# A change to a kernel

A Trainium2 kernel in raw Bass. Each change is traced through the code before it is run; then its result is given, and at the end why.

## The inputs

From the reference program:

~~~python
D_MODEL = 1024
BATCH = 1
SEQ = 256
DEPTH = 2
N_META = 16
N_MIXERS = 2
RMS_EPS = 1e-6
MLA_HEADS = 8
QK_NOPE = 128
QK_ROPE = 64
V_HEAD = 128
Q_LORA = 384
KV_LORA = 256
MLA_WIDTH = MLA_HEADS * V_HEAD
ROPE_BASE = 10000.0
Q_BLOCK = 128
MASK_VALUE = -1e30
LRU_WIDTH = 1024
LRU_BLOCKS = 4
LRU_BLOCK = LRU_WIDTH // LRU_BLOCKS
CONV_WIDTH = 4
LRU_C = 8.0
N_HEADS = 8
HEAD_DIM = 128
N_KV_HEADS = 2
ROPE_FRACTION_DIV = 4
ROPE_THETA = 500000.0
IDX_HEADS = 8
IDX_DIM = 64
TOPK_MAX = 256
CONF_WIDTH = D_MODEL
CONF_KERNEL = 31
SC_WIDTH = D_MODEL
SC_KERNEL = 3
FFN_DIM = 2816
FFN_KERNEL = 3
N_BRANCH = 3
NORM_EPS = 1e-6
Q_COLS = N_HEADS * HEAD_DIM
KV_COLS = N_KV_HEADS * HEAD_DIM
IQ_COLS = IDX_HEADS * IDX_DIM
IK_COLS = IDX_DIM
IW_COLS = IDX_HEADS
A_COLS = 2 * CONF_WIDTH
C_COLS = 3 * SC_WIDTH
G_COLS = N_BRANCH * D_MODEL
_IN_SIZES = (Q_COLS, KV_COLS, KV_COLS, IQ_COLS, IK_COLS, IW_COLS, A_COLS, C_COLS, G_COLS)
N_IN = sum(_IN_SIZES)
DEPTH_3 = 1
RET_HEADS = 4
def setup_inputs(seed=0):
    out = dict(first_inputs(seed))
    for name, value in second_inputs(seed + 1).items():
        if name != "x":
            out[name + "_2"] = value
    for name, value in third_inputs(seed + 2).items():
        if name != "x":
            out[name + "_3"] = value
    return out
def setup_inputs(seed=0):
    import zlib
    import numpy as np
    out = dict(_drawn_inputs(seed))
    spreads = {}
    factors = {'a_norm_g': 6.054,
     'a_q_norm_g': 8.0,
     'a_kv_norm_g': 8.0,
     'b_norm_g': 4.168,
     'b_b_rg': 8.0,
     'b_b_ig': 7.77,
     'q_norm_g_2': 5.581,
     'k_norm_g_2': 5.243,
     'conf_conv_b_2': 4.467,
     'conf_ln_b_2': 8.0,
     'ffn_conv_b_2': 4.617,
     'norm1_w_3': 6.365,
     'q_norm_w_3': 8.0,
     'k_norm_w_3': 8.0,
     'norm2_w_3': 5.666}
    for name, (base, spread) in spreads.items():
        noise = np.random.default_rng([zlib.crc32(name.encode()), seed]).standard_normal(out[name].shape)
        drawn = base * np.exp(spread * noise) if base else spread * noise
        out[name] = __import__('jax').numpy.asarray(drawn.astype(out[name].dtype))
    for name, factor in factors.items():
        out[name] = (out[name] * factor).astype(out[name].dtype)
    return out
~~~

## The kernel

This version passes the check below. Parts that the changes do not touch are left out, as marked.

~~~python
from collections import defaultdict
from contextlib import ExitStack, contextmanager
import numpy as np
import concourse.bass as bass
from concourse import mybir
F32 = mybir.dt.float32
ACT = mybir.ActivationFunctionType
ALU = mybir.AluOpType
AX = mybir.AxisListType
P = 128
D = 1024
ND = D // P
S = 256
# ... lines 14 to 24 left out
def columns(w, cols, nk0=0, nk=None):
    k = w.shape[0] // P
    nk = nk or k
    return w.reshape(k, P, w.shape[1])[nk0:nk0 + nk][:, :, cols].transpose(1, 0, 2)
# ... lines 29 to 34 left out
def evens(w, col):
    return quarters(w, col, range(0, w.shape[0] // P, 2), 1)
def stream_plan():
    out = []
    def add(stage, weight, layer=0, **kw):
        out.append((stage, weight, layer, kw))
    def pl(stage, weight, layer, its, per, nk, cols_of, part=None):
        add(stage, weight, layer, its=its, n=per, size=nk * len(cols_of(0, 0)),
            part=part or (lambda w, it, q: columns(w, cols_of(it, q))))
# ... lines 44 to 46 left out
        add(stage, weight, layer, its=its, n=per, size=2048, part=lambda w, it, q: evens(w, col(it, q)))
# ... lines 48 to 68 left out
    for l in range(2):
# ... lines 70 to 75 left out
        pl(n + "iq", "w_in_2", l, 1, 2, 8, seq(iqo))
        pl(n + "ik", "w_in_2", l, 1, 1, 8, lambda it, q: span(iko, 72))
# ... lines 78 to 86 left out
        fast(n + "attn", "w_attn_out_2", l, 3, 1, lambda it, q: 256 * it + 256)
# ... lines 88 to 119 left out
FAST = [f"L{l}.{part}" for l in range(2) for part in ("a", "attn", "o", "up", "down")]
# ... lines 121 to 144 left out
    at = 0
# ... lines 146 to 150 left out
def pack_params(inputs):
    cols = []
    for name, n in SPEC:
# ... lines 154 to 163 left out
        else:
            k, c = v.shape
            cols.append(v.reshape(k, c // P, P).transpose(2, 1, 0).reshape(P, -1))
        assert cols[-1].shape[1] == n, name
# ... lines 168 to 171 left out
def rope_table(T, dim, rot, base, reps):
    half = rot // 2
    pos = np.arange(T, dtype=np.float32)
    inv = np.power(np.float32(base), -np.arange(0, rot, 2, dtype=np.float32) / np.float32(rot)).astype(np.float32)
    ang = (pos[:, None] * inv[None, :]).T
    c, s = np.ones((dim, T), np.float32), np.zeros((dim, T), np.float32)
    c[:half] = c[half:rot] = np.cos(ang)
    s[:half], s[half:rot] = -np.sin(ang), np.sin(ang)
    swap = np.zeros((dim, dim), np.float32)
    for i in range(half):
        swap[i, i + half] = swap[i + half, i] = 1
    for i in range(rot, dim):
        swap[i, i] = 1
    return np.tile(c, (reps, 1)), np.tile(s, (reps, 1)), np.kron(np.eye(reps, dtype=np.float32), swap)
CONST = {}
def constants():
    parts, at = [], 0
    def add(name, a):
        nonlocal at
        a = np.asarray(a, np.float32).reshape(P, -1)
        CONST[name] = (at, a.shape[1])
        at += a.shape[1]
        parts.append(a)
    add("ident", np.eye(P))
    add("ones", np.ones((P, P)))
    one, at_row = np.zeros((2, P, 32)), np.arange(P)
    one[0, :, 16], one[1, at_row, 16 + at_row // 64] = 1, 1
    add("pick", one[0])
    add("pick64", one[1])
    add("dup", np.concatenate([np.kron(np.ones((1, 2)), np.eye(64))] * 2, 0))
    for name, args in (("mla", (TA, ROPE, ROPE, 10000.0, 2)), ("attn", (S, 128, 32, 500000.0, 1)),
                       ("idx", (S, 64, 16, 500000.0, 2)), ("ret", (S, 128, 128, 10000.0, 1))):
# ... lines 204 to 210 stand in the diff
    causal = np.where(k <= q, 0.0, NEG)
    add("mask0", causal[0:128, 0:128])
    add("mask1", causal[128:256, 0:256])
    add("mask2", causal[256:384, 0:TA])
    lg = np.log1p(-np.exp2(-5.0 - np.arange(4, dtype=np.float32)))
    n, m = np.arange(S)[None, :], np.arange(S)[:, None]
    for h in range(4):
        d = np.where(n >= m, np.exp(np.maximum(n - m, 0) * np.float64(lg[h])), 0.0)
        add(f"decay{h}.0", d[0:128, :])
        add(f"decay{h}.1", d[128:256, 128:256])
    return np.ascontiguousarray(np.concatenate(parts, 1))
CONSTANTS = constants()
class Counts:
    def __init__(self):
        self.events = {}
        self.turns = {}
        self.banks = {}
        self.known = False
# ... lines 229 to 233 left out
class Engine:
# ... lines 235 to 238 left out
    def value(self, sem, n, back=0):
        if self.loop is None:
            return n
        per = self.counts.turns.get((self.name, self.loop[0]), {}).get(sem, 0)
        return n if per == 0 else self.loop[1] * per + n
    def done(self, sem, event=None):
        self.count[sem] += 1
        if event is not None:
            turns = self.loop[2] if self.loop else 1
            per = self.counts.turns.get((self.name, self.loop[0]), {}).get(sem, 0) if self.loop else 0
            self.counts.events[event] = (sem, self.count[sem], per, turns, self.loop[0] if self.loop else None)
        return self.sems[sem], 1
    def step(self, event=None):
        return self.done(self.name + "_step", event)
    def at(self, event):
        sem, n, per, turns, loop = self.counts.event(event)
        if self.loop and loop == self.loop[0]:
            return self.sems[sem], (n if per == 0 else self.loop[1] * per + n)
        return self.sems[sem], n + per * (turns - 1)
    def at_turn(self, event, turn):
        sem, n, per, turns, loop = self.counts.event(event)
        return self.sems[sem], n + per * turn
    def at_turn_before(self, event):
        sem, n, per, turns, loop = self.counts.event(event)
        assert n > per or not self.counts.known, event
        return self.sems[sem], (self.loop[1] * per + (n - per) if per else n)
    def last(self, before=0):
        sem = self.name + "_step"
        return self.sems[sem], self.value(sem, self.count[sem] - before)
# ... lines 268 to 280 left out
    def frees(self, key, event=None):
# ... lines 282 to 294 left out
        before = self.value(what, self.count[what])
# ... lines 296 to 299 left out
        self.before = before
# ... lines 301 to 312 left out
def write_program(nc, wstream, params, consts, tokens, out, counts):
# ... lines 314 to 316 left out
    with ExitStack() as ctx:
        def sb(name, shape):
            return ctx.enter_context(nc.sbuf_tensor(name, shape, F32))
        def sem(name):
            return ctx.enter_context(nc.semaphore(name))
        ring = sb("ring", [P, 2, SLOT])
        cst = sb("cst", [P, CONSTANTS.shape[1]])
# ... lines 324 to 332 left out
        decay = sb("decay", [P, 8 * 8])
        zero = sb("zero", [P, 4])
        gains_f = decay[:, 56:64]
        ARENA = 31000
        arena = sb("arena", [P, ARENA])
        at = [0]
        def area(n, t):
            a = at[0]
            at[0] += n * t
            assert at[0] <= ARENA, at[0]
            return arena[:, a:a + n * t].rearrange("p (n t) -> p n t", t=t)
        psum = [ctx.enter_context(nc.psum_tensor(f"bank{b}", [P, 512], F32)) for b in range(8)]
        def C(name, rows=slice(0, P)):
            a, n = CONST[name]
            return cst[rows, a:a + n]
        def G(name, j):
            return par[:, bass.ds(PARAMS[name] + j, 1)]
        names = ["act_step", "dve_step", "pool_step", "main_done", "side_done",
# ... lines 351 to 356 stand in the diff
        FIRST = 2 * P
        gate, th = area(8, TA), area(8, TA)
        up = area(8, TA + 3)
        in_b = at[0]
        lat, latn = area(5, TA), area(5, TA)
        kr0, kr = area(1, TA), area(2, TA)
        qn, qr0, qr, kn = area(9, TA), area(4, TA), area(5, TA), area(8, TA)
        vv = area(3, D)
        probt = area(2, 512)
        prob1 = area(6, 3 * P)
        y1 = area(8, TA)
        xg_a = y1
        at[0] = in_b
        uc, tr, ti, aa, ty, hs, yb = (area(8, TA) for _ in range(7))
        xg_b = hs
        at[0] = 0
        cp, ac = area(8, S + CK - 1), area(8, S)
        sg = area(24, S)
        qk0, qk = area(10, S), area(10, S)
        v2 = area(2, 2 * P)
        iq0, iq, ik0, ik = area(4, S), area(4, S), area(1, S), area(1, S)
# ... lines 378 to 388 left out
        xg_l, xg_f = ya, qk0[:, 0:ND, :]
# ... lines 390 to 393 left out
        sum_ya_l, sum_mg_l = sums_of(arena[:, 0:16 * P]), sums_of(flat(qk)[:, 0:16 * P])
        mixed = {"h_res": flat(h_res[:, :, :])[:, 0:SLOT], "ya": flat(ya), "mg": flat(mg),
                 "iq": arena[:, 8 * (2 * S + CK - 1) + 24 * S + 20 * S + 4 * P:][:, 0:SLOT]}
        sum_down_l = sums_of(arena[:, 8 * (2 * S + CK - 1) + 24 * S:][:, 0:44 * P])
        at[0] = 0
# ... lines 399 to 420 left out
        for L in ("L0", "L1"):
            sums_at.update({(L, "x"): sum_x_l, (L, "ya"): sum_ya_l, (L, "mg"): sum_mg_l, (L, "up"): sum_up_l})
        for r, ks in enumerate(DOWN_PAIRS):
            for L, where in (("L0", sum_down_l), ("L1", sum_down_l), ("C", sum_down_c)):
# ... lines 425 to 433 left out
        def home_of(block):
            first = slot_of((*block[:2], 0, 0))
            if slot_of(block) == first:
                return "h_res"
            return "c" if block[0] == "C" else {"a": "ya", "attn": "iq", "o": "iq", "up": "mg", "down": "mg"}[block[1]]
        def mixed_of(block):
            return mixed[home_of(block)][:, 0:4 * pairs_of(block) * P]
        def before_in_home(block):
            same = [b for b in fast_blocks[:fast_blocks.index(block)] if home_of(b) == home_of(block)]
            return same[-1] if same else None
        block = ctx.enter_context(nc.Block())
        TILES = {S: ((0, P), (P, P)), TA: ((0, P), (P, P), (2 * P, META))}
        QT = [(0, 128, 128), (128, 128, 256), (256, 16, TA)]
        down_rows = [(0, 8), (8, 8), (16, 6)]
        LN_G, LN_B = "conf_ln_g_2", "conf_ln_b_2"
        def inverse(key, T=S):
            return tmp[:, {"NKV": 0, "NQ": 2, "N3": 2}.get(key, 1), 0:T]
        def causal_heads(e, pe, mm, L, heads, q, k, v, block_of, beside=None, pair=False, ends=True):
            pr = probs3 if L == "C." else probs
# ... lines 453 to 459 stand in the diff
                mm(b, slice(0, P), slice(0, P), q(h)[:, 0:P], k(h)[:, 0:P])
                mm(b, slice(0, P), slice(P, P + S), q(h)[:, P:S], k(h)).then_inc(*e.side_done((L + "s", h)))
            def turned(h):
                pe.wait_ge(*e.at((L + "p", h)))
                b = e.take("side", (L + "pt", h))
                pe.wait_ge(*e.emptied((L + "pt", h)))
                for c in range(3):
                    ins = mm(b, slice(0, P), slice(P * c, P * c + P), pr[:, h % 2, P * c:P * c + P], C("ident"),
                             transpose=True)
                ins.then_inc(*e.side_done((L + "pt", h)))
            def output(h):
                rows = slice(0, P)
                pe.wait_ge(*e.at((L + "pts", h)))
                for event in ([(("C", "mv", 1, 0), part) for part in ("c11", "c12", "c22")] if pair else [(L + "v2",)]):
                    pe.wait_ge(*e.at(event))
                b = e.take("side", (L + "o", h))
                pe.wait_ge(*e.emptied((L + "o", h)))
                mm(b, rows, slice(0, S), v(h, 0), pts[:, h % 2, 0:S], True, False)
                mm(b, rows, slice(P, S), v(h, 1), pts[:, h % 2, S:S + P],
                   False, True).then_inc(*e.side_done((L + "o", h)))
            for h in range(heads + 1):
                if h < heads:
                    logits(h)
                    block_of(h)
                    turned(h)
                    if beside:
                        beside(h)
                if 1 <= h < heads or h >= 1 and ends:
                    output(h - 1)
            return output
# ... lines 490 to 536 left out
        def _(pe):
            e = Tensor("pe", pe, sems, counts)
            def mm(b, rows, cols, lhs, rhs, start=True, stop=True, transpose=False):
                o = psum[b][rows, cols]
# ... lines 541 to 543 left out
            def halves(stage, q, nk, widths, rhs, T, first=True, last=True, held=None, ready=None,
# ... lines 545 to 580 left out
            def blocks(stage, nk, rhs, T, ready=None, tiles=2, token_major=()):
                kw = next(p[3] for p in plan if p[0] == stage)
                def body(i):
                    for q in range(kw["n"]):
                        halves(stage, q, nk, [P] * tiles, rhs, T, ready=ready if q == 0 else None, token_major=q in token_major)
# ... lines 586 to 590 left out
            def out_product(stage, rhs, T, ready=None, split=None):
                for q in range(4):
                    halves(stage, q, 8, [P, P], rhs, T, ready=None if q else ready, split=None if q else split)
# ... lines 594 to 669 left out
            def unscaled(stage, keys, xg, T):
                def totals():
                    for key in keys:
                        stream_total(key, T, sq_f if key == "L0.n1" else sq)
                for q in range(2):
                    halves(stage, q, 8, [P, P], lambda k: xg[:, k, 0:T], T,
# ... lines 676 to 685 left out
            def row_spread(key, pairs, per):
                i0 = CONST["ident"][0]
                pe.wait_ge(*e.at((key, "inv")))
                for p in range(pairs):
                    b = e.take("side", (key, "spread", p))
                    pe.wait_ge(*e.emptied((key, "spread", p)))
                    for c in range(2):
                        for r in range(per):
                            row, n = i0 + per * (2 * p + c) + r, P // per
                            ins = mm(b, slice(n * r, n * r + n), slice(S * c, S * c + S),
                                     cst[:, row:row + 1].broadcast_to([P, n]), tmp[:, 0, 0:S])
# ... lines 697 to 712 left out
            def swapped(key, p, swap, src):
                b = e.take("side", (key, p))
                pe.wait_ge(*e.emptied((key, p)))
                for c in range(2):
                    ins = mm(b, slice(0, P), slice(S * c, S * c + S), C(swap), src[:, 2 * p + c, :])
                ins.then_inc(*e.side_done((key, p)))
# ... lines 719 to 724 left out
            halves("A.lat0", 0, 8, [P, P], raw, TA, ready=[("N1", "xg", j) for j in range(ND)])
            pe.wait_ge(tables_in, 16)
            stream_total("N1", TA, sq)
            halves("A.lat1", 0, 8, [P, P], raw, TA)
            halves("A.lat2", 0, 8, [P, ROPE], raw, TA)
# ... lines 730 to 743 left out
            for j in range(4):
# ... lines 745 to 747 left out
                mm(b, slice(0, P), slice(0, TA), C("mla.swap"), qr0[:, j, :]).then_inc(*e.side_done(("qr", j)))
# ... lines 749 to 802 left out
            pe.wait_ge(*e.at(("prob1", "zero")))
# ... lines 804 to 835 left out
            for l in range(2):
                L = f"L{l}."
                unscaled(L + "a0", ["N3", "L0.n1"] if l == 0 else [L + "n1"], xg_l, S)
# ... lines 839 to 842 left out
                blocks(L + "iq", 8, x256, S)
                halves(L + "ik", 0, 8, [72], x256, S)
                pe.wait_ge(*e.at((L + "qk", "sq", 9)))
                pe.wait_ge(*e.at((F, "cp", 2)))
                row_sums(L + "qk", 10, "pick", 1)
                pe.wait_ge(*e.at((L + "ik0",)))
                b = e.take("side", (L + "ik",))
                pe.wait_ge(*e.emptied((L + "ik",)))
                mm(b, slice(0, P), slice(0, S), C("dup", slice(0, 64)), ik0[0:64, 0, :])
                mm(b, slice(0, P), slice(S, 2 * S), C("idx.dupswap", slice(0, 64)),
                   ik0[0:64, 0, :]).then_inc(*e.side_done((L + "ik",)))
                i0 = CONST["ident"][0]
                b = e.take("side", (L + "iw",))
                pe.wait_ge(*e.emptied((L + "iw",)))
                for t in range(2):
                    ins = mm(b, slice(0, P), slice(8 * t, 8 * t + 8), ik0[64:72, 0, P * t:P * t + P],
                             cst[64:72, i0 + 64:i0 + 72])
                ins.then_inc(*e.side_done((L + "iw",)))
                blocks(L + "g0", 8, x256, S)
                blocks(L + "g1a", 8, x256, S)
                row_spread(L + "qk", 5, 1)
# ... lines 864 to 879 stand in the diff
                    n = P * (t + 1)
# ... lines 881 to 892 stand in the diff
                    pe.wait_ge(*e.at(event))
                def branch_block(h):
                    if h < 4:
                        halves(L + "conf", h, 8, [P, P], lambda k: yc[:, k, :], S)
                        return
                    if h == 4:
# ... lines 899 to 905 stand in the diff
                halves(L + "o0", 0, 8, [P, P], lambda k: mg[:, k, :], S,
                       ready=[(L + "attn0", "m", 0, t) for t in range(2)] + [(F, "m", k // 2) for k in range(6)], late=2)
                fast_stage(F, "o", 3, 1, of_tokens(mg), (F, "mg"), None)
                unscaled(L + "up0", [L + "n2"], xg_f, S)
                fast_ffn(f"L{l}", hf, 4)
            unscaled("C.mqk0", ["C.n1"], xg_c, S)
            fast_stage("C", "mqk", 2, 1, of_tokens(xn), ("C", "x"), normed("C.n1"))
            fast_stage("C", "mv", 2, 1, of_tokens(xn), ("C", "x"), None, token_major=True)
            fast_stage("C", "rqk", 4, 1, of_tokens(xn), ("C", "x"), None)
            pe.wait_ge(*e.at(("C.mqk", "sq", 7)))
            row_sums("C.mqk", 8, "pick64", 2)
            values, gates = ((lambda its, part=part, tm=tm: [
                fast_block(("C", part, it, 0), ("C", part, it, 0), of_tokens(xn), ("C", "x"), token_major=tm)
                for it in its]) for part, tm in (("rv", True), ("rg", False)))
            values((0, 1))
            for p in (0, 2, 1, 3):
                for part in ("c11", "c12", "c22"):
                    pe.wait_ge(*e.at((("C", "rqk", p, 0), part)))
                swapped("C.rot", p, "ret.swap", rqk0)
# ... lines 925 to 961 left out
            output = causal_heads(e, pe, mm, "C.", 8, lambda h: mqk[64 * (h % 2):64 * (h % 2) + 64, h // 2, :],
# ... lines 963 to 965 left out
            for q in range(2):
                halves("C.moba", q, 4, [P] * 4, lambda k: mo[:, k, :], S,
# ... lines 968 to 971 left out
            halves("C.ret0", 0, 8, [P, P], lambda k: retn[:, k, :], S)
            fast_stage("C", "ret", 3, 1, of_tokens(retn), ("C", "retn"), None)
            halves("C.o0", 0, 8, [P, P], lambda k: mg3[:, k, :], S,
# ... lines 975 to 979 left out
            for r, (k0, nk) in enumerate(down_rows):
                if r == 1:
                    turned_out(2, [2])
                held = halves("C.down3", 0, nk, [P, P], lambda k: hf3[:, k0 + k, :], S,
# ... lines 984 to 986 left out
        def _(act):
# ... lines 988 to 990 left out
            def out_of(key, dst, rows=P, T=S, func=ACT.Copy, event=None, free=True, **kw):
                act.wait_ge(*e.at(("pe", key)))
                b = e.bank_of(key)
                ins = act.activation(dst, psum[b][0:rows, 0:T], func, **kw)
# ... lines 995 to 1008 left out
            def boundary(needs, key, buf, gain, xg):
                act.activation(small[:, 58:59], small[:, 62:63], ACT.Sqrt).then_inc(*e.step())
                tiles = 2 if needs[-1] == needs[-2] else 1
                for n in range(ND // tiles):
                    pair = range(tiles * n, tiles * n + tiles)
                    for j in pair:
                        act.wait_ge(*e.at(needs[j]))
                        act.activation(xg[:, j, 0:buf.shape[2]], buf[:, j, :], ACT.Copy,
                                       scale=G(gain, j)).then_inc(*e.step((key, "xg", j)))
                    for j in pair:
                        act.activation(sq[:, j, 0:buf.shape[2]], buf[:, j, :], ACT.Square).then_inc(*e.step((key, "sq", j)))
# ... lines 1020 to 1052 left out
            for g in range(2):
                if g == 1:
                    exp1(0)
                for t, (_, nq, _) in enumerate(QT):
                    if (g, t) == (0, 2):
                        act.wait_ge(*e.at(("vv", "zero")))
                    out_of(("A.v", g, t), vv[0:nq, t, 512 * g:512 * g + 512], rows=nq, T=512, event=("vv", g, t))
# ... lines 1060 to 1097 left out
            for j in range(ND):
                act.wait_ge(*e.at(("B.out", "x", j)))
                act.activation(xg_l[:, j, :], h_res[:, j, META:TA], ACT.Copy,
                               scale=gains_f[:, j:j + 1]).then_inc(*e.step(("L0.n1", "xg", j)))
                act.activation(sq[:, j, 0:S], h_res[:, j, META:TA], ACT.Square).then_inc(*e.step(("N3", "sq", j)))
                act.activation(sq_f[:, j, :], h_res[:, j, META:TA], ACT.Square,
                               scale=G("final_norm_g", j)).then_inc(*e.step(("L0.n1", "sq", j)))
            act.wait_ge(*e.at(("L0.n1", "mean")))
            act.activation(inverse("L0.n1"), inverse("L0.n1"), ACT.Sqrt, scale=1.0 / D).then_inc(*e.step(("L0.n1", "rms")))
# ... lines 1107 to 1145 left out
            for l in range(2):
# ... lines 1147 to 1155 left out
                    first_product((F, "a", it, 0))
                    first_product((F, "a", it, 1))
                    for part in ("c11", "c12", "c22"):
                        act.wait_ge(*e.at(((F, "a", it, 1), part)))
                    act.activation(flat(ac[:, 2 * it + 2:2 * it + 4, :]), flat(fo_p[1]), ACT.Tanh,
                                   scale=0.5).then_inc(*e.step((F, "ag", it)))
                with e.turns(L + "q", 2) as i:
                    for q in range(2):
                        for t in range(2):
                            j = 4 * i + 2 * q + t
                            out_of((L + "q", q, t), tile(qk0, j), event=(L + "q0", q, t))
                            act.wait_ge(*e.at((L + "q0", q, t)))
                            act.activation(tile(sq, j)[:, 0:S], tile(qk0, j), ACT.Square).then_inc(*e.step())
                for t in range(2):
                    out_of((L + "kv", 0, t), qk0[:, 8 + t, :], event=(L + "k0", t))
                    square(sq[:, 8 + t, 0:S], qk0[:, 8 + t, :], (L + "qk", "sq", 8 + t), (L + "k0", t))
                for t in range(2):
                    out_of((L + "kv", 1, t), v2[:, t, :], event=(L + "v2",))
# ... lines 1174 to 1179 stand in the diff
                b = e.bank_of((L + "qk", "sum"))
                act.activation(tmp[0:16, 0, 0:S], psum[b][0:16, 0:S], ACT.Sqrt, scale=1.0 / P,
# ... lines 1182 to 1187 stand in the diff
                for j in range(8):
                    act.wait_ge(*e.at((L + "z", j)))
                    act.activation(ac[:, j, :], yc[:, j, :], ACT.Tanh).then_inc(*e.step((L + "zt", j)))
                for c in range(2):
                    with e.turns(f"{L}cx{c}", 2) as i:
                        for q, dst in ((0, ys), (1, scp[:, :, 2:S + 2])):
                            for t in range(2):
                                out_of((f"{L}cx{c}", q, t), tile(dst, 4 * c + 2 * i + t), event=(f"{L}cx{c}", "in", q, t))
                for t in range(2):
                    n = P * (t + 1)
                    for j in range(4):
                        if (t, j) >= (0, 2):
                            act.wait_ge(*e.at((L + "score", t - (j < 2), (j + 2) % 4)))
                        act.wait_ge(*e.at(("pe", (L + "idx", t, j))))
                        b = e.bank_of((L + "idx", t, j))
                        two = psum[b][:, :].rearrange("p (r n) -> p r n", r=2)[:, :, 0:n]
                        dst = rel[:, j % 2, :].rearrange("p (r n) -> p r n", r=2)[:, :, 0:n]
                        act.activation(dst, two, ACT.Relu).then_inc(*e.frees((L + "idx", t, j), (L + "rel", t, j)))
# ... lines 1206 to 1212 left out
                for part in ("attn", "o"):
# ... lines 1214 to 1257 left out
            act.wait_ge(*e.at(("C.mqk", "zero")))
# ... lines 1259 to 1330 left out
        def _(pool):
# ... lines 1332 to 1335 left out
            pool.memset(zero[:, :], 0.0).then_inc(*e.step(("memsets",)))
            pool.memset(kr[:, :, :], 0.0).then_inc(*e.step(("kr", "zero")))
            pool.memset(qn[:, 8, :], 0.0).then_inc(*e.step(("qn", "zero")))
            pool.memset(qr[:, 4, :], 0.0).then_inc(*e.step(("qr", "zero")))
            pool.memset(vv[:, 2, :], 0.0).then_inc(*e.step(("vv", "zero")))
            for h in range(2):
                pool.memset(prob1[:, 3 * h + 2, :], 0.0).then_inc(*e.step(("prob1", "zero")))
# ... lines 1343 to 1353 left out
            pool.wait_ge(*e.at(("L0.n1", "sq", 0)))
            for j in range(1, ND - 2):
                for key, squares in (("N3", sq), ("L0.n1", sq_f)):
# ... lines 1357 to 1362 left out
            def mix(block):
# ... lines 1364 to 1371 left out
                if block[2:] == (0, 0) and block[1] in ("a", "attn", "o", "up", "mqk", "ret"):
                    pool.tensor_tensor(out=m[:, 0:size], in0=w[:, size:2 * size], in1=w[:, 0:size],
                                       op=ALU.subtract).then_inc(*e.step(("mix1", block)))
                    pool.tensor_tensor(out=m[:, size:2 * size], in0=w[:, 2 * size:3 * size], in1=w[:, size:2 * size],
                                       op=ALU.subtract).then_inc(*e.step(("mix1b", block)))
                else:
                    pool.tensor_tensor(out=m[:, 0:2 * size], in0=w[:, size:3 * size], in1=w[:, 0:2 * size],
                                       op=ALU.subtract).then_inc(*e.step(("mix1", block)))
                    e.counts.events["mix1b", block] = e.counts.events["mix1", block]
                pool.wait_ge(*e.at(("mix1b", block)))
                pool.tensor_tensor(out=m[:, 2 * size:3 * size], in0=m[:, size:2 * size], in1=w[:, 0:size],
                                   op=ALU.add).then_inc(*e.step(("mix2", block)))
                pool.wait_ge(*e.at(("mix2", block)))
                pool.tensor_tensor(out=m[:, 3 * size:4 * size], in0=w[:, 3 * size:4 * size],
                                   in1=m[:, 2 * size:3 * size], op=ALU.subtract).then_inc(*e.step(("mixed", block)))
            for L in ("L0", "L1", "C"):
                if L != "L0":
                    gather(L + ".n1", S, sq)
# ... lines 1390 to 1395 stand in the diff
        def _(dve):
            e = Engine("dve", dve, sems, counts)
            def tile(buf, j):
                return buf[:, bass.ds(j, 1), :].rearrange("p o t -> p (o t)")
            def stt(out, a, scalar, b, op0, op1):
                return dve.scalar_tensor_tensor(out=out, in0=a, scalar=scalar, in1=b, op0=op0, op1=op1)
            def invert(key, T=S):
                dve.wait_ge(*e.at((key, "rms")))
                dve.reciprocal(inverse(key, T), inverse(key, T)).then_inc(*e.step((key, "inv")))
                dve.wait_ge(*e.at((key, "inv")))
            def scaled(key, norm, dst, rows=P, T=S, event=None, free=True):
                dve.wait_ge(*e.at(("pe", key)))
                b = e.bank_of(key)
                dve.tensor_tensor(dst, psum[b][0:rows, 0:T], inverse(norm, T)[0:rows], ALU.mult).then_inc(*e.frees(key, event))
            def normed(key, xg, T=S):
                factor = inverse(key, T)
                if T == S:
                    factor = inverse_p
# ... lines 1414 to 1425 left out
            def rotate(key, out, src, name, T, event, rows=slice(0, P)):
                dve.wait_ge(*e.at(("pe", key)))
                b = e.bank_of(key)
                dve.tensor_tensor(out, src, C(name + ".cos")[:, 0:T], ALU.mult).then_inc(*e.step())
                dve.wait_ge(*e.last())
                dve.tensor_tensor(tmp[:, 3, 0:T], psum[b][:, 0:T], C(name + ".sin")[:, 0:T], ALU.mult).then_inc(*e.frees(key, (key, "sin")))
                dve.wait_ge(*e.at((key, "sin")))
# ... lines 1433 to 1445 left out
            scaled(("A.lat2", 0, 1), "N1", kr0[0:ROPE, 0, :], rows=ROPE, T=TA, event=("kr0",))
# ... lines 1447 to 1507 left out
            dve.tensor_tensor(tmp[:, 1, :], psum[b][:, 0:TA], C("mla.cos"), ALU.mult).then_inc(*e.frees(("kr", 0), ("krc",)))
            dve.wait_ge(*e.at(("pe", ("kr", 1))))
            b = e.bank_of(("kr", 1))
            dve.tensor_tensor(tmp[:, 3, :], psum[b][:, 0:TA], C("mla.sin"), ALU.mult).then_inc(*e.frees(("kr", 1), ("krs",)))
            dve.wait_ge(*e.at(("krc",)))
            dve.wait_ge(*e.at(("krs",)))
            dve.wait_ge(*e.at(("kr", "zero")))
# ... lines 1515 to 1556 left out
            dve.wait_ge(*e.at(("prob1", "zero")))
# ... lines 1558 to 1569 left out
            for j in range(ND):
                dve.tensor_scalar(up[:, j, 0:3], zero[:, 0:3], 0.0, None, ALU.mult).then_inc(*e.step())
# ... lines 1572 to 1641 left out
            dve.wait_ge(*e.at(("pe", ("L0.n1", "sum"))))
            b = e.bank_of(("L0.n1", "sum"))
            stt(inverse("L0.n1"), inverse("N3"), RMS_EPS * D, psum[b][:, 0:S], ALU.mult,
                ALU.add).then_inc(*e.frees(("L0.n1", "sum"), ("L0.n1", "mean")))
# ... lines 1646 to 1684 left out
                dve.wait_ge(*e.at((key, "rms")))
                dve.reciprocal(tmp[0:16, 0, 0:S], tmp[0:16, 0, 0:S]).then_inc(*e.step((key, "inv")))
            def spread_norm(key, pairs, gain, src, dst, event):
                for p in range(pairs):
                    dve.wait_ge(*e.at(("pe", (key, "spread", p))))
                    b = e.bank_of((key, "spread", p))
                    stt(dst[:, 2 * p:2 * p + 2, :].rearrange("p n t -> p (n t)"),
                        src[:, 2 * p:2 * p + 2, :].rearrange("p n t -> p (n t)"), G(gain(p), 0), psum[b][:, :],
                        ALU.mult, ALU.mult).then_inc(*e.frees((key, "spread", p), (event, p)))
            def rotate_pair(key, p, out, src, name, event):
                cos, sin = (C(f"{name}.{f}")[:, 0:S].unsqueeze(1).broadcast_to([P, 2, S]) for f in ("cos", "sin"))
                o = out[:, 2 * p:2 * p + 2, :]
                dve.tensor_tensor(o, src[:, 2 * p:2 * p + 2, :], cos, ALU.mult).then_inc(*e.step((key, "cos", p)))
                dve.wait_ge(*e.at(("pe", (key, p))))
                b = e.bank_of((key, p))
                dve.tensor_tensor(tmp[:, 2:4, 0:S], psum[b][:, :].rearrange("p (n t) -> p n t", t=S), sin,
                                  ALU.mult).then_inc(*e.frees((key, p), (key, "sin", p)))
                dve.wait_ge(*e.at((key, "cos", p)))
# ... lines 1703 to 1708 stand in the diff
                dve.tensor_scalar(tmp[:, 2, 0:S], psum[b][:, 0:S], 1.0 / (P * n), None, ALU.mult).then_inc(*e.frees((key, "mean"), (key, "mu")))
                dve.wait_ge(*e.at((key, "mu")))
                for j in range(n):
                    dve.tensor_tensor(of(j), of(j), tmp[:, 2, 0:S], ALU.subtract).then_inc(*e.step((key, "c", j)))
            def gated_block(stage, q, first_gate, first, gates, dst):
                for t in range(2):
                    j = 2 * q + t
                    dve.wait_ge(*e.at(("pe", (stage, q, t))))
                    b = e.bank_of((stage, q, t))
                    out = dst[:, j, :] if first else tmp[:, t, 0:S]
                    stt(out, gates[:, first_gate + j, :], 1.0, psum[b][:, 0:S], ALU.add,
                        ALU.mult).then_inc(*e.frees((stage, q, t), (stage, "y", q, t)))
                if not first:
                    for t in range(2):
                        j = 2 * q + t
                        dve.wait_ge(*e.at((stage, "y", q, t)))
                        dve.tensor_tensor(dst[:, j, :], dst[:, j, :], tmp[:, t, 0:S], ALU.add).then_inc(*e.step((stage, "m", q, t)))
            def gated(stage, first_gate, first, gates, dst):
# ... lines 1727 to 1741 left out
            def unite(key, out, cols, *after, token_major=False):
# ... lines 1743 to 1754 left out
                dve.tensor_tensor(partial[:, 1:3, :], y[:, P:3 * P].rearrange("p (n t) -> p n t", t=P),
                                  partial[:, 0:1, :].broadcast_to([P, 2, P]), ALU.add).then_inc(*e.step((key, "u34")))
                dve.wait_ge(*e.at((key, "u34")))
                dve.tensor_tensor(view[:, 1, 0, :], x[:, P:2 * P], u4, ALU.add).then_inc(*e.frees((key, "x"), (key, "c12")))
                dve.tensor_tensor(view[:, :, 1, :], y[:, 0:2 * P].rearrange("p (n t) -> p n t", t=P),
                                  partial[:, 2:3, :].broadcast_to([P, 2, P]), ALU.add).then_inc(*e.frees((key, "y"), (key, "c22")))
                for part in ("c11", "c12", "c22"):
                    dve.wait_ge(*e.at((key, part)))
            def sum_acts(sums, lo, hi, first=0):
                n = lo.shape[1]
# ... lines 1765 to 1786 left out
            for l in range(2):
# ... lines 1788 to 1817 left out
                dve.memset(tmp[:, 0, 0:S], 0.0).then_inc(*e.step((L + "qk", "zero")))
# ... lines 1819 to 1832 left out
                        dve.tensor_tensor(x_res[:, j, :], x_res[:, j, :], inverse("N3"), ALU.mult).then_inc(*e.step(("N3", "xn", j)))
                rows_inverse(L + "qk")
                dve.wait_ge(*e.at(("pe", (L + "ik",))))
                b = e.bank_of((L + "ik",))
                dve.tensor_tensor(ik[:, 0, :], psum[b][:, 0:S], C("idx.cos"), ALU.mult).then_inc(*e.step((L + "ikc",)))
                dve.tensor_tensor(tmp[:, 3, 0:S], psum[b][:, S:2 * S], C("idx.sin"), ALU.mult).then_inc(*e.frees((L + "ik",), (L + "iks",)))
                dve.wait_ge(*e.at((L + "ikc",)))
                dve.wait_ge(*e.at((L + "iks",)))
                dve.tensor_tensor(ik[:, 0, :], ik[:, 0, :], tmp[:, 3, 0:S], ALU.add).then_inc(*e.step((L + "ikr",)))
                dve.wait_ge(*e.at(("pe", (L + "iw",))))
                b = e.bank_of((L + "iw",))
                dve.tensor_scalar(small[:, 32:48], psum[b][:, 0:16], 8 ** -0.5 * 64 ** -0.5, None, ALU.mult).then_inc(*e.frees((L + "iw",), (L + "iws",)))
                spread_norm(L + "qk", 5, lambda p: g("q_norm_g_2" if p < 4 else "k_norm_g_2"), qk0, qk0, L + "qkn")
                centred(L + "ln", 8, lambda j: ac[:, j, :])
                dve.wait_ge(*e.at((L + "ln", "rms")))
                dve.reciprocal(sq[:, 0, 0:S], sq[:, 0, 0:S]).then_inc(*e.step((L + "ln", "inv")))
                dve.wait_ge(*e.at((L + "ln", "inv")))
                for j in range(ND):
                    dve.tensor_tensor(ac[:, j, :], ac[:, j, :], sq[:, 0, 0:S], ALU.mult).then_inc(*e.step((L + "zn", j)))
# ... lines 1852 to 1866 stand in the diff
                    dve.tensor_tensor(scp[:, j, 2:S + 2], ys[:, j, :], scp[:, j, 2:S + 2], ALU.mult).then_inc(*e.step((L + "scp", j)))
                dve.wait_ge(*e.at((L + "iws",)))
                for t in range(2):
                    n = P * (t + 1)
                    score = tmp[:, t, 0:n]
                    for j in range(4):
                        dve.wait_ge(*e.at((L + "rel", t, j)))
                        for r in range(2):
                            src = C(f"mask{t}") if (j, r) == (0, 0) else score
                            head = 32 + 8 * t + 2 * (2 * (j % 2) + r) + j // 2
                            stt(score, rel[:, j % 2, S * r:S * r + n], small[:, head:head + 1],
                                   src, ALU.mult, ALU.add).then_inc(*e.step((L + "score", t, j)))
                            dve.wait_ge(*e.last())
                top = small[:, 48:56], decay[:, 48:56]
                for k in range(TOPK // 8):
                    for t in range(2):
                        n = P * (t + 1)
                        cur = tmp[:, t, 0:n] if k == 0 else pen[:, t, 0:n]
# ... lines 1885 to 1939 left out
                for it in range(3):
                    tiles = slice(2 * it + 2, 2 * it + 4)
                    unite((F, "attn", it, 0), both_p, 0, *([(F, "y", it - 1)] if it else []))
# ... lines 1943 to 2008 left out
            dve.memset(tmp[:, 0, 0:S], 0.0).then_inc(*e.step(("C.mqk", "zero")))
# ... lines 2010 to 2029 left out
            def rotated(p):
                rotate_pair("C.rot", p, rqk, rqk0, "ret", ("C.rqk", p))
            for it in range(4):
                unite(("C", "rv", it, 0), rv, S * it, token_major=True)
                if it >= 1:
                    rotated((0, 2, 1)[it - 1])
            unite(("C", "rg", 0, 0), rg[:, 0:2, :], 0)
            rotated(3)
# ... lines 2038 to 2096 left out
                dve.tensor_tensor(mg3[:, tiles, :], mg3[:, tiles, :], tmp[:, 0:2, 0:S], ALU.add).then_inc(*e.step(("C", "m", it)))
# ... lines 2098 to 2132 left out
                dve.tensor_tensor(hf3[:, 2 * it + 2:2 * it + 4, :], fo3, fo_p[1], ALU.mult).then_inc(*e.step(("C", "hf", it + 1)))
# ... lines 2134 to 2141 left out
def kernel(**inputs):
# ... lines 2143 to 2158 left out
    def program(counts):
        nc = bacc.Bacc("TRN2", target_bir_lowering=False, num_devices=1)
        args = [nc.dram_tensor(n, a.shape, mybir.dt.from_np(a.dtype), kind="ExternalInput").ap()
# ... lines 2162 to 2171 left out
~~~

## The check

Each version is built for the chip and then run in the instruction-level simulator with its race detector on. The run must end, and the outputs must be finite and agree with the reference within bounds. A version can fail by a data race, a semaphore race, a deadlock, NaN or inf, wrong values, a read of memory that it has not written, or a refusal by the build. The simulator fills memory that was never written with NaN and refuses most reads of bytes that still belong to an earlier tile.

## Change 1, to the kernel above

~~~diff
--- before.py
+++ after.py
@@ -204,7 +204,8 @@
         c, s, w = rope_table(*args)
         add(name + ".cos", c)
         add(name + ".sin", s)
-        add(name + ".swap", w)
+        if name not in ("attn", "idx"):
+            add(name + ".swap", w)
         if name in ("mla", "idx"):
             add(name + ".dupswap", np.concatenate([np.kron(np.ones((1, 2)), w[:64, :64])] * 2, 0))
     q, k = np.arange(TA + 256)[:, None], np.arange(TA)[None, :]
@@ -351,6 +352,7 @@
                  "slot_done0", "slot_done1"] + [f"bank_free{b}" for b in range(8)]
         sems = {n: sem(n) for n in names}
         sems["landed0"], sems["landed1"] = sem("landed0"), sem("landed1")
+        iq_halves, qk_halves = sem("iq_halves"), sem("qk_halves")
         tables_in, params_in, gains_in, consts_in, stored = (
             sem(n) for n in ("tables_in", "params_in", "gains_in", "consts_in", "stored"))
         tokens_in = [sem(f"tokens_in{c}") for c in range(2)]
@@ -453,7 +455,7 @@
             pts = probt3 if L == "C." else probt2
             def logits(h):
                 for event in ([(L + "mqkn", h // 4), (L + "mqkn", 2 + h // 4)] if pair else
-                              [(L + "rotated", h // 2), (L + "rotated", 4)]):
+                              [(L + "rotated",)]):
                     pe.wait_ge(*e.at(event))
                 b = e.take("side", (L + "s", h))
                 pe.wait_ge(*e.emptied((L + "s", h)))
@@ -864,16 +866,7 @@
                 centre_sums(L + "ln", 8, lambda j: ac[:, j, :], [(L + "ac",)])
                 blocks(L + "g1b", 8, x256, S)
                 square_sums(L + "ln", 8)
-                for p in range(2):
-                    pe.wait_ge(*e.at((L + "iq0",)))
-                    swapped(L + "iq", p, "idx.swap", iq0)
-                for p in (4, 0):
-                    pe.wait_ge(*e.at((L + "qkn", p)))
-                    swapped(L + "rot", p, "attn.swap", qk0)
                 blocks(L + "cx0", 8, x256, S)
-                for p in (1, 2, 3):
-                    pe.wait_ge(*e.at((L + "qkn", p)))
-                    swapped(L + "rot", p, "attn.swap", qk0)
                 blocks(L + "cx1", 8, x256, S)
                 pe.wait_ge(*e.at((L + "ikr",)))
                 for t in range(2):
@@ -881,12 +874,12 @@
                     for j in range(4):
                         r, j2 = j // 2, j % 2
                         rows = slice(64 * r, 64 * r + 64)
-                        pe.wait_ge(*e.at((L + "iqr", j2)))
+                        pe.wait_ge(*e.at((L + "iqr",)))
                         b = e.take("side", (L + "idx", t, j))
                         pe.wait_ge(*e.emptied((L + "idx", t, j)))
                         for s_ in range(2):
                             ins = mm(b, slice(0, P), slice(S * s_, S * s_ + n),
-                                     iq[rows, 2 * j2 + s_, P * t:P * t + P], ik[rows, 0, 0:n])
+                                     iq0[rows, 2 * j2 + s_, P * t:P * t + P], ik[rows, 0, 0:n])
                         ins.then_inc(*e.side_done((L + "idx", t, j)))
                 blocks(L + "cb", 8, x256, S)
                 for event in [(L + "yc", j) for j in range(ND)]:
@@ -899,7 +892,7 @@
                         for j in range(ND):
                             pe.wait_ge(*e.at((L + "ys", j)))
                     halves(L + "sc", h - 4, 8, [P, P], lambda k: ys[:, k, :], S)
-                causal_heads(e, pe, mm, L, 8, lambda h: qk[:, h, :], lambda h: qk[:, 8 + h // 4, :],
+                causal_heads(e, pe, mm, L, 8, lambda h: qk0[:, h, :], lambda h: qk0[:, 8 + h // 4, :],
                              lambda h, t: v2[:, t, P * (h // 4):P * (h // 4) + P], branch_block)
                 halves(L + "attn0", 0, 8, [P, P], lambda k: ya[:, k, :], S, ready=[(L + "ya", h) for h in range(8)], late=2)
                 fast_stage(F, "attn", 3, 1, of_tokens(ya), (F, "ya"), None)
@@ -1174,6 +1167,11 @@
                 for q in range(2):
                     for t in range(2):
                         out_of((L + "iq", q, t), iq0[:, 2 * q + t, :], event=(L + "iq0",))
+                act.wait_ge(*e.at((L + "iq0",)))
+                act.wait_ge(*e.at(("iq", "zero")))
+                for r in (0, 64):
+                    for a, b in ((r, r + 8), (r + 8, r)):
+                        act.dma_start(iq[a:a + 8, :, :], iq0[b:b + 8, :, :]).then_inc(iq_halves, 16)
                 out_of((L + "ik", 0, 0), ik0[0:72, 0, :], rows=72, event=(L + "ik0",))
                 act.wait_ge(*e.at(("pe", (L + "qk", "sum"))))
                 act.wait_ge(*e.at((L + "qk", "zero")))
@@ -1182,6 +1180,10 @@
                                bias=small[0:16, 62:63]).then_inc(*e.frees((L + "qk", "sum"), (L + "qk", "rms")))
                 gates(L + "g0", 0)
                 gates(L + "g1a", 12, 1)
+                for p in range(5):
+                    act.wait_ge(*e.at((L + "qkn", p)))
+                for a, b in ((0, 16), (16, 0)):
+                    act.dma_start(qk[a:a + 16, :, :], qk0[b:b + 16, :, :]).then_inc(qk_halves, 16)
                 centred_squares(L + "ln", 8, lambda j: ac[:, j, :])
                 gates(L + "g1b", 16, 2)
                 root((L + "ln", "var"), sq[:, 0, 0:S], D, RMS_EPS, (L + "ln", "rms"))
@@ -1390,6 +1392,8 @@
                 for b in fast_blocks:
                     if b[0] == L and b[1:] == ("up", 0, 0):
                         gather(L + ".n2", S, sq)
+                    if b == ("L0", "attn", 0, 0):
+                        pool.memset(iq[:, :, :], 0.0).then_inc(*e.step(("iq", "zero")))
                     if b[0] == L:
                         mix(b)
         @block.vector
@@ -1703,6 +1707,13 @@
                 dve.wait_ge(*e.at((key, "sin", p)))
                 dve.tensor_tensor(o, o, tmp[:, 2:4, 0:S], ALU.add).then_inc(*e.step(event))
                 dve.wait_ge(*e.at(event))
+            def rotate_in_place(a, halves, name, rows, event):
+                cos, sin = (C(f"{name}.{f}", rows)[:, 0:S].unsqueeze(1).broadcast_to(a.shape) for f in ("cos", "sin"))
+                dve.tensor_tensor(halves, halves, sin, ALU.mult).then_inc(*e.step((event, "sin")))
+                dve.tensor_tensor(a, a, cos, ALU.mult).then_inc(*e.step((event, "cos")))
+                dve.wait_ge(*e.at((event, "sin")))
+                dve.wait_ge(*e.at((event, "cos")))
+                dve.tensor_tensor(a, a, halves, ALU.add).then_inc(*e.step(event))
             def centred(key, n, of):
                 dve.wait_ge(*e.at(("pe", (key, "mean"))))
                 b = e.bank_of((key, "mean"))
@@ -1852,15 +1863,13 @@
                 for j in range(ND):
                     dve.wait_ge(*e.at((L + "zn", j)))
                     dve.tensor_scalar(yc[:, j, :], ac[:, j, :], G(g(LN_G), j), G(g(LN_B), j), ALU.mult, ALU.add).then_inc(*e.step((L + "z", j)))
-                for p in range(2):
-                    rotate_pair(L + "iq", p, iq, iq0, "idx", (L + "iqr", p))
-                for p in (4, 0):
-                    rotate_pair(L + "rot", p, qk, qk0, "attn", (L + "rotated", p))
+                dve.wait_ge(iq_halves, 64 * (l + 1))
+                rotate_in_place(iq0[:, :, :], iq[:, :, :], "idx", slice(0, P), (L + "iqr",))
+                dve.wait_ge(qk_halves, 32 * (l + 1))
+                rotate_in_place(qk0[0:32, :, :], qk[0:32, :, :], "attn", slice(0, 32), (L + "rotated",))
                 for j in range(ND):
                     dve.wait_ge(*e.at((L + "zt", j)))
                     stt(yc[:, j, :], ac[:, j, :], 1.0, yc[:, j, :], ALU.add, ALU.mult).then_inc(*e.step((L + "yc", j)))
-                for p in (1, 2, 3):
-                    rotate_pair(L + "rot", p, qk, qk0, "attn", (L + "rotated", p))
                 for j in range(ND):
                     for q in range(2):
                         dve.wait_ge(*e.at((f"{L}cx{j // 4}", "in", q, j % 2)))
~~~

### Trace

1. The diff in order.
 - Constants: `attn.swap` and `idx.swap` go, and the later offsets shift.
 - Semaphores: `iq_halves` and `qk_halves` are new.
 - `logits`: one wait `(L + "rotated",)`.
 - PE: seven `swapped` calls per layer go, with their waits on `iq0` and `qkn`. Index products read `iq0` after `(L + "iqr",)`, and attention reads `qk0`.
 - ACT: four DMAs `iq0`→`iq`, then two DMAs `qk0`→`qk`.
 - Pool: one memset of `iq`.
 - DVE: `rotate_in_place` replaces seven `rotate_pair` calls.

2. Constants: does a removed table have another reader? Printed names are `mla.swap`, `ret.swap` and `idx.dupswap`, and all three are still added. `CONST` records offsets as they are built, so the shift is followed. The lines that load the constants are left out.

3. Arithmetic of the index rotation. `("idx", (S, 64, 16, 500000.0, 2))` gives half = 8 and reps = 2. Rows 0-15 and 64-79 rotate; elsewhere cos is 1 and sin is 0.
 The loop `for r in (0, 64)` copies 8-15 to 0-7, 0-7 to 8-15, 72-79 to 64-71 and 64-71 to 72-79. This is what the swap matrix did on rotating rows. Sin rows hold -sin then +sin, so `a*cos + halves*sin` is the old result.
 On the other rows `halves` is multiplied by 0, which is harmless only if the bytes are finite; step 5 takes that up.

4. Attention rotation. `(S, 128, 32, ...)` gives half = 16: rows 0-15 and 16-31 exchange, and all 32 rows of `qk[0:32]` are written by the two DMAs. Rows 32-127 have cos 1 and sin 0, so leaving them alone is exact. `spread_norm` has dst `qk0`, so those rows already hold normalised data under the name that PE now reads. Shapes are [32, 10, 256] against a [32, 256] table broadcast; both SBUF inputs start at partition 0, the same quadrant. Legal on DVE.

5. Are the unswapped rows of `iq` written in both layers? In L0 the Pool memset covers all of `iq`, and ACT waits `("iq", "zero")` before its DMAs. In L1 there is no memset.
 The home `mixed["iq"]` begins at 8*(512+30)+44*256+512 = 16112, the start of `iq0`; `iq` is 17136 to 18160. Mixed weights may lie there in L1. They are finite, and 0 times finite is 0, so L1 adds nothing wrong.

6. Can the memset hit live bytes? With TA = 272, `iq` overlaps phase B's `ty` (15256-17432) and `hs` (17432-19608), and phase A's `kn` and `vv`.
 Pool has passed `pool.wait_ge(*e.at(("L0.n1", "sq", 0)))`, an ACT step behind `("B.out", "x", 0)`. That product contracts over every block of phase B's output, so the scan buffers were consumed. `sum_down_l` ends at 10480+5632 = 16112, below `iq`; `sum_mg_l` is in `qk`; `sum_ya_l` is at 0-2048. The place of `sum_x_l` is left out, so an overlap there cannot be tested.

7. Can waiting for the memset deadlock ACT? Pool reaches it after mixing the L0 "a" blocks. ACT reaches the wait after the `a`, `q` and `kv` drains, so PE has already consumed those mixes. `mix(("L0","attn",0,0))` comes after the memset on Pool, so its waits cannot delay it. No cycle.

8. DMA ordering for `iq`. ACT waits `(L + "iq0",)`, the last of four drains; the removed PE code used this same event before reading all of `iq0`, and the Trainium skill (PSUM page) says the ScalarE queue is strict FIFO.
 Each of the four DMAs adds 16: 64 after L0, 128 after L1. DVE waits `64 * (l + 1)`, which needs all four in full. Could L1 increments satisfy the L0 wait? L1's DMAs follow L1's products, which follow L0's index scores and so DVE's L0 wait. The Trainium skill's DMA page warns that two DMAs sharing one semaphore make intermediate values meaningless; only the total is awaited here.

9. DMA ordering for `qk`. ACT waits all five `(L + "qkn", p)`, then sends 2*16 = 32; DVE waits 32, then 64. In L0 `sum_mg_l` overwrites `qk` after DVE's rotation. In L1 the copy follows `qkn`, behind PE's L1 spread products, after L0's reads of those sums. No open WAW.

10. Does ACT's wait for `qkn` close a cycle? DVE's `spread_norm` needs PE `row_spread`, which PE issues after `g0` and `g1a`; ACT drains both before the wait. DVE's earlier `rows_inverse`, `ik` and `iw` need ACT work that precedes it too. `centred` comes after `spread_norm` on DVE, so ACT's later `centred_squares` blocks nothing here.

11. Same-engine hazards on DVE. The Trainium skill says the DRAIN does not make a same-engine read-after-write safe. In `rotate_in_place` the two products touch different buffers, both events are awaited, then the add runs. The read of `qk0` after `spread_norm` is covered by the chain `qkn` → ACT → DMA → `qk_halves`. The in-place write of `qk0` or `iq0` follows completion of the DMAs that read them.

12. PE's new reads. `pe.wait_ge(*e.at((L + "iqr",)))` follows the add over all four tiles of `iq0`; `(L + "rotated",)` follows the add over all ten tiles of `qk0`. Later writers: `xg_f` over `qk0` is written after the `o` stage, behind all logits on PE. The `attn` mixes may reuse `iq0` at 16112; their wait is left out, but `iq`, in the same home, was already read by these same index products.

13. Removed waits. `rotate_pair` used `tmp[:, 2:4]`, now untouched, so scores in `tmp[:, 0:2]` lose no protection; PE's reads of `tmp[:, 0]` ended before `spread_norm` passed its own waits. `cx0` and `cx1` can issue earlier on PE, but ACT still drains them after `zt`. Side banks still go through `take` and `emptied`.

14. Weighing. No printed line breaks order, values or legality. The riskiest new access is the Pool memset of aliased `iq` in L0, closed for printed buffers by the wait on `("L0.n1", "sq", 0)` and, towards its users, by ACT's wait on `("iq", "zero")`. The remaining doubt is an unseen alias. The forecast is a pass.

Verdict before the run: it passes the check (chance of passing: 77 in 100).

### Result

The version deadlocked.

~~~text
DeadlockException: Deadlock detected!
simulate(): machine quiescent with 8 timeline(s) still parked — deadlock:
  Core 0: SP waits for PE, PE waits for ACT, ACT waits for PL, PL waits for SP.
  The program has branches, so an instruction said to be still to come may never run.
  Core 0: SP is stuck at I-20511 (FusedRegOps, just before kernel.py:512): slot_done1 (Sem106) is 23 and must be >= 24. PE I-2418 (Matmult, kernel.py:545) would add 1, but comes 24 instructions after I-2383, where PE is stuck; 104 more instructions would add to it.
  Core 0: PE is stuck at I-2383 (EventSemaphore, just before kernel.py:545): bank_free0 (Sem107) is 30 and must be >= 31. ACT I-10405 (Activation, kernel.py:987) would add 1, but comes 4 instructions after I-10400, where ACT is stuck; 93 more instructions would add to it.
  Core 0: ACT is stuck at I-10400 (DMACopy, kernel.py:1174): pool_step (Sem102) is 50 and must be >= 325. PL I-12521 (TensorTensor, kernel.py:1375) would add 1, but comes 1 instruction after I-12520, where PL is stuck; 460 more instructions would add to it.
  Core 0: PL is stuck at I-12520 (EventSemaphore, just before kernel.py:1375): landed0 (Sem115) is 400 and must be >= 656. SP I-242 (DMACopy, kernel.py:512) adds 16 on each pass of its loop, and SP is stuck in that loop at I-20511; 99 more instructions would add to it.
  Core 0: DVE is stuck at I-15566 (Reciprocal, kernel.py:1690): bank_free4 (Sem111) is 11 and must be >= 12. ACT I-10408 (Activation, kernel.py:1179) wou
~~~

## Trying a fix

ACT is stuck at its `iq` DMA: `pool_step` is 50 and must reach 325, the count recorded for `("iq", "zero")`. The loop `for L in ("L0", "L1", "C")` walks all of `fast_blocks` on each pass, and the added test `b == ("L0", "attn", 0, 0)` lacks a check of `L`. Pool therefore clears `iq` three times, and `done` overwrites the event's count, so ACT waits for the clear in the "C" pass. Pool needs `landed0` at 656 and has 400; SP needs `slot_done1` from PE; PE needs `bank_free0` from ACT. That closes the circle. DVE's line, cut off, also shows a wait on ACT. Step 7 counted one memset. The clear must run in the "L0" pass only; guarding its test also removes the two late clears.

~~~diff
--- before.py
+++ after.py
@@ -1393,5 +1393,5 @@
                     if b[0] == L and b[1:] == ("up", 0, 0):
                         gather(L + ".n2", S, sq)
-                    if b == ("L0", "attn", 0, 0):
+                    if L == "L0" and b == ("L0", "attn", 0, 0):
                         pool.memset(iq[:, :, :], 0.0).then_inc(*e.step(("iq", "zero")))
                     if b[0] == L:
~~~

With one memset, the event's count lies after the L0 "a" mixes and before the attn mix, so Pool reaches it without needing the stalled products. The neighbouring `up` test already checks `b[0] == L`. In L1 the unswapped rows keep finite earlier data. The deadlock hid everything after the `iq` copies: an alias of `iq` or `qk` in left-out lines could still race, as could the in-place rotation. The printed orderings hold, so a pass is likelier. Chance of passing: 82 in 100.

The patched version passed the check.

The run confirms the guard, in the simulator and not on a chip: the patch cures the deadlock and keeps the whole change. It gives up only two clears of `iq` that nothing needs; no other printed place needs mending.

## Why change 1 failed

The rule comes from `done` and `at`: an event name keeps only its last record, and `at` makes the wait's count from the record that `counts.event` gives it. The body of `counts.event` is left out, but the patch, which removes only the two later clears, ends the deadlock, so ACT had been given a later record than that of the L0 clear. A name that one engine signals on several passes of a build loop therefore stands, for another engine's wait, for the last pass.

Before the change ACT met no wait on Pool at this point. PE's `swapped` exchanged the rows, and `rotate_pair` wrote `iq` whole, so no clear was needed.

A chip would be harmed: the debugging page of the Trainium skill names an unsatisfiable set of semaphore waits as a usual cause of a hang.

The trace in hindsight. Step 7 went wrong: "Pool reaches it after mixing the L0 "a" blocks", ending in "No cycle". It took the memset to run once and did not run the enclosing loop by hand, although the neighbouring lines carry `b[0] == L` and the new test does not.

Step 8 already applied the rule that decides the case, treating `(L + "iq0",)` as the last of four drains.

Step 1's "one memset of `iq`" counts the printed line, which the build issues three times. Step 7's remark that the waits of `mix(("L0","attn",0,0))` cannot delay the memset holds for the first memset, not for the third, which ACT awaits. Step 5 is false for the failing version where it says "In L1 there is no memset"; it is true of the patched version. Step 6 tested the aliasing of the L0 memset only. Step 14's "No printed line breaks order, values or legality" is false: the printed test in Pool's loop does, and the ACT wait on which the step rested its pass is the one that deadlocks. The recounted addresses, 16112 for `iq0` and 17136 to 18160 for `iq`, are right.

To carry over. When a change adds an instruction with a recorded event inside nested build loops, count how often its condition holds over all loops, and resolve another engine's wait on that event name to its last record.
